# A change to a kernel

A Trainium2 kernel in raw Bass. Each change is traced through the code before it is run; then its result is given, and at the end why.

## The inputs

From the reference program:

~~~python
D_MODEL = 1024
BATCH = 1
SEQ = 512
DEPTH = 1
CHUNK = 64
MIX_WIDTH = D_MODEL
GM_WIDTH = MIX_WIDTH // 2
GM_BLOCK = 128
GM_GROUPS = 4
GM_CH = GM_WIDTH // GM_GROUPS
MLA_HEADS = 8
QK_NOPE = 64
QK_ROPE = 32
QK_DIM = QK_NOPE + QK_ROPE
V_DIM = 64
MLA_WIDTH = MLA_HEADS * V_DIM
Q_LORA = 384
KV_LORA = 256
ROPE_THETA = 10000.0
Q_BLOCK = 128
IN_COLS = 2 * GM_WIDTH + Q_LORA + KV_LORA + QK_ROPE
N_EXPERTS = 64
TOP_K = 8
N_GROUPS = 8
TOPK_GROUPS = 4
EXPERT_FF = 256
SHARED_FF = 256
ROUTED_SCALE = 2.5
EXPERT_BLOCK = 8
EPS = 1e-6
kernel_name = "hybrid_gmlp_mla_moe_adaln_trunk"
_drawn_inputs = setup_inputs
def setup_inputs(seed: int = 0) -> dict:
    key = jax.random.key(seed)
    ks = jax.random.split(key, 32)
    L, D = DEPTH, D_MODEL
    def nrm(k, shape, scale):
        return jax.random.normal(k, shape, dtype=jnp.float32) * scale
    def gain(k, shape):
        return 1.0 + 0.02 * jax.random.normal(k, shape, dtype=jnp.float32)
    offset = jax.random.randint(ks[2], (BATCH, 1), 0, 256, dtype=jnp.int32) * CHUNK
    positions = offset + jnp.arange(SEQ, dtype=jnp.int32)[None, :]
    return {
        "x": nrm(ks[0], (BATCH, SEQ, D), 1.0),
        "c": nrm(ks[1], (BATCH, D), 1.0),
        "positions": positions,
        "norm_mix_g": gain(ks[3], (L, D)),
        "norm_ffn_g": gain(ks[4], (L, D)),
        "w_ada": nrm(ks[5], (L, D, 6 * D), 0.5 * D ** -0.5),
        "b_ada": nrm(ks[6], (L, 6 * D), 0.02),
        "w_in": nrm(ks[7], (L, D, IN_COLS), D ** -0.5),
        "gm_ln_g": gain(ks[8], (L, GM_GROUPS, GM_CH)),
        "gm_ln_b": nrm(ks[9], (L, GM_GROUPS, GM_CH), 0.02),
        "gm_ws": nrm(ks[10], (L, GM_GROUPS, GM_BLOCK, GM_BLOCK), GM_BLOCK ** -0.5),
        "gm_bs": gain(ks[11], (L, GM_GROUPS, GM_BLOCK)),
        "q_a_g": gain(ks[12], (L, Q_LORA)),
        "w_q_up": nrm(ks[13], (L, Q_LORA, MLA_HEADS * QK_DIM), Q_LORA ** -0.5),
        "kv_a_g": gain(ks[14], (L, KV_LORA)),
        "w_kv_up": nrm(ks[15], (L, KV_LORA, MLA_HEADS * (QK_NOPE + V_DIM)), KV_LORA ** -0.5),
        "q_norm_g": gain(ks[16], (L, QK_DIM)),
        "k_norm_g": gain(ks[17], (L, QK_DIM)),
        "out_norm_g": gain(ks[18], (L, MIX_WIDTH)),
        "w_out": nrm(ks[19], (L, MIX_WIDTH, D), MIX_WIDTH ** -0.5),
        "w_router": nrm(ks[20], (L, D, N_EXPERTS), D ** -0.5),
        "router_bias": nrm(ks[21], (L, N_EXPERTS), 0.01),
        "w_exp_gate": nrm(ks[22], (L, N_EXPERTS, D, EXPERT_FF), D ** -0.5),
        "w_exp_up": nrm(ks[23], (L, N_EXPERTS, D, EXPERT_FF), D ** -0.5),
        "w_exp_down": nrm(ks[24], (L, N_EXPERTS, EXPERT_FF, D), EXPERT_FF ** -0.5),
        "w_sh_gate": nrm(ks[25], (L, D, SHARED_FF), D ** -0.5),
        "w_sh_up": nrm(ks[26], (L, D, SHARED_FF), D ** -0.5),
        "w_sh_down": nrm(ks[27], (L, SHARED_FF, D), SHARED_FF ** -0.5),
    }
def setup_inputs(seed=0):
    import zlib
    import numpy as np
    out = dict(_drawn_inputs(seed))
    spreads = {}
    factors = {'norm_mix_g': 4.232,
     'gm_ln_g': 27.906,
     'gm_ln_b': 32.392,
     'gm_bs': 23.117,
     'q_a_g': 8.0,
     'kv_a_g': 4.703,
     'q_norm_g': 5.923,
     'k_norm_g': 8.0,
     'out_norm_g': 3.948,
     'norm_ffn_g': 2.926}
    for name, (base, spread) in spreads.items():
        noise = np.random.default_rng([zlib.crc32(name.encode()), seed]).standard_normal(out[name].shape)
        drawn = base * np.exp(spread * noise) if base else spread * noise
        out[name] = __import__('jax').numpy.asarray(drawn.astype(out[name].dtype))
    for name, factor in factors.items():
        out[name] = (out[name] * factor).astype(out[name].dtype)
    return out
~~~

## The kernel

This version passes the check below. Parts that the changes do not touch are left out, as marked.

~~~python
from contextlib import ExitStack
import numpy as np
import concourse.bass as bass
from concourse import mybir
F32 = mybir.dt.float32
F32R = mybir.dt.float32r
I32 = mybir.dt.int32
ALU = mybir.AluOpType
ACT = mybir.ActivationFunctionType
AX = mybir.AxisListType
P = 128
KB = 1024
# ... lines 13 to 25 left out
def trunk_kernel(nc, a, out):
    S, D = a["x"].shape[1:]
    T = S // P
    C = D // P
    GW = a["gm_ln_g"].shape[1] * a["gm_ln_g"].shape[2]
    GG, GB = a["gm_ws"].shape[1:3]
    QL, KL = a["q_a_g"].shape[1], a["kv_a_g"].shape[1]
    QC, KC = QL // P, KL // P
    QD = a["q_norm_g"].shape[1]
    H = a["w_q_up"].shape[2] // QD
    KVD = a["w_kv_up"].shape[2] // H
# ... lines 37 to 39 left out
    RH = ROPE // 2
    IN = a["w_in"].shape[2]
    LAT = IN - 2 * GW
    NE, _, FF = a["w_exp_gate"].shape[1:]
    FC = FF // P
# ... lines 45 to 53 stand in the diff
    inv_freq = (1.0 / (np.float32(ROPE_THETA) ** (np.arange(0, ROPE, 2, dtype=np.float32) / np.float32(ROPE)))).astype(np.float32)
    h2_dram = nc.dram_tensor("h2_rows", [S, D + NE], F32).ap()
    out_rows = out.rearrange("b s d -> (b s) d")
    with ExitStack() as ctx:
        SLAB = 207 * KB
        ctx.enter_context(nc.sbuf_tensor("slab", [P, SLAB // 4], F32))
        base = nc.sbuf_base - SLAB
        def at(name, kb, shape, dt=F32):
            return nc.alloc_sbuf_tensor_at(name, shape, dt, offset=base + int(kb * KB))
        def sem(name):
            return ctx.enter_context(nc.semaphore(name))
# ... lines 65 to 80 stand in the diff
        w_q = at("w_q_sb", 126, [P, QC, H * QD])
        w_kv = at("w_kv_sb", 135, [P, KC, H * KVD])
        q = at("q_sb", 96, [P, T, H, QD])
        k = at("k_sb", 108, [P, T, H, QD])
# ... lines 85 to 111 left out
        gffn = at("gffn", 124, [P, D])
# ... lines 113 to 135 left out
        HC = C // 2
# ... lines 137 to 163 left out
        place = [186.0]
        def small(name, shape, dt=F32):
            t = at(name, place[0], shape, dt)
            place[0] += -(-int(np.prod(shape[1:])) // 8) / 32
            assert place[0] <= 207, name
            return t
        ident = small("ident", [P, P])
        ones = small("ones", [P, P])
# ... lines 172 to 175 left out
        part = small("part", [P, 1])
        backward = small("backward", [P, T])
        epsc = small("epsc", [P, 1])
# ... lines 179 to 186 stand in the diff
        latss = small("latss", [P, T, 2])
        qkss = small("qkss", [P, 2, T, H])
        oss = small("oss", [P, T, 2])
        xeT_high.append(at("xeT_high1", place[0], [P, C, P], F32R))
        xeT_low.append(at("xeT_low1", place[0] + 4, [P, C, P], F32R))
        ln_g = small("ln_g", [P, GW])
        ln_b = small("ln_b", [P, GW])
        ws_raw = small("ws_raw", [P, GG, GB])
        lsq = at("lsq", place[0], [P, QL])
        ws_low = small("ws_low", [P, GG, GB])
        bsT = small("bsT", [P, GG])
        qa_g = small("qa_g", [P, QC])
        kva_g = small("kva_g", [P, KC])
        qn_g = small("qn_g", [P, QD])
        kn_g = small("kn_g", [P, QD])
# ... lines 202 to 205 left out
        ang = small("ang", [P, T, RH])
        turns = small("turns", [P, T, RH])
        cos = small("cos", [P, T, RH])
        sin = small("sin", [P, T, RH])
# ... lines 210 to 212 left out
        slots = [small(f"slots{i}", [P, 2]) for i in range(4)]
        list_i = small("list_i", [P, 2 * MAXX], I32)
        list_f = small("list_f", [P, 2 * MAXX])
# ... lines 216 to 229 stand in the diff
            "up_mm", "up_ok", "sq_ok", "ssq_ok", "qstd_ok", "ang_ok", "trig_ok", "qk_ok", "qkT_tr", "qkT_ok"))
        (s_mm, nmax_ok, exp_ok, pT_tr, pT_ok, av_mm, o_ok, mix_v, oss_ok, ostd_ok, orstd_ok, mix_ok, mixT_tr, out_mm,
         x1_ok, ss2_ok, std2_ok, h2_ok, st_h2, h2T_tr, h2T_ok, rt_mm, sco_ok, selm_ok, pos_mm, lmat_ok, list_mm,
         list_ok) = (sem(n) for n in (
# ... lines 234 to 236 left out
        flip_set, key_ok, key_tr, found_ok, found_tr, foundT_ok, flip_mm, src_ok, wts_ok, st_w, w_ok = (sem(n) for n in (
            "flip_set", "key_ok", "key_tr", "found_ok", "found_tr", "foundT_ok", "flip_mm", "src_ok", "wts_ok", "st_w", "w_ok"))
        (sgu_mm, ssilu_ok, shw_ok, shT_tr, shT_ok, sd_mm, sh_ok) = (sem(n) for n in (
            "sgu_mm", "ssilu_ok", "shw_ok", "shT_tr", "shT_ok", "sd_mm", "sh_ok"))
        ld_gu = [[sem(f"ld_gu{half}_{i}") for i in range(2)] for half in range(2)]
        ld_d = [sem("ld_d0"), sem("ld_d1")]
        ld_xe = [sem(f"ld_xe{i}") for i in range(4)]
        gu_high_ok = [sem("gu_high0_ok"), sem("gu_high1_ok")]
        gu_low_ok = [sem("gu_low0_ok"), sem("gu_low1_ok")]
        (d_high_ok, d_low_ok, xe_high_ok, xe_low_ok, hwT_high_ok, hwT_low_ok, gu_mm0, st_y, bias_zero, wup_high_ok, wup_ok, latT_low_ok, wout_high_ok, wout_ok, mixT_high_ok, mixT_low_ok) = (sem(n) for n in (
            "d_high_ok", "d_low_ok", "xe_high_ok", "xe_low_ok", "hwT_high_ok", "hwT_low_ok", "gu_mm0", "st_y", "bias_zero", "wup_high_ok", "wup_ok", "latT_low_ok", "wout_high_ok", "wout_ok", "mixT_high_ok", "mixT_low_ok"))
        (oh_ok, idx_mm, idx_ok, xeT_tr, gu_mm, silu_ok, hw_ok, hwT_tr, d_mm,
         oute_ok, st_x, posx_ok) = (sem(n) for n in (
# ... lines 250 to 269 left out
        apart_sem = {"sp": sem("sp_apart"), "pool": sem("pool_apart")}
# ... lines 271 to 281 left out
        def extra_blocks(eng, step):
            eng.wait_ge(list_ok, 2)
            n = eng.value_load(nextra[0:1, 0:1], min_val=0, max_val=MAXX)
            with eng.If(n > 0):
                with eng.Fori(0, n) as i:
# ... lines 287 to 293 stand in the diff
        w_ada_v = a["w_ada"][0].rearrange("(p c) n -> p c n", c=C)
        def bcast(ap, n):
            return ap.rearrange("l n -> (l n)").unsqueeze(0).to_broadcast([P, n])
        lat_cuts = [(n0, min(n0 + BANK, LAT)) for n0 in range(0, LAT, BANK)]
# ... lines 298 to 303 left out
        ups = [(w_q_high[:], w_q_low[:], w_q[:])] + [(w_kv_high[c][:], w_kv_low[:, c], w_kv[:, c]) for c in range(KC)]
        block = ctx.enter_context(nc.Block())
        @block.sync
# ... lines 307 to 337 stand in the diff
            sp.wait_ge(proj_mm, U0 + T)
            sp.dma_start(w_out[:, 0:C // 2], w_out_v[:, 0:C // 2]).then_inc(ld_wout[0], 16)
            sp.dma_start(w_r[:], a["w_router"][0].rearrange("(p c) n -> p c n", c=C)).then_inc(ld["wr"], 16)
            sp.wait_ge(qk_ok, 2)
            sp.dma_start(gffn[:], bcast(a["norm_ffn_g"], D)).then_inc(ld["gffn"], 16)
            for t in range(T - 1):
                sp.wait_ge(h2_ok, t + 1)
                sp.dma_start(h2_dram[t * P:(t + 1) * P, 0:D], h2[:, t]).then_inc(st_h2, 16)
            sp.wait_ge(out_mm, 2 * T)
            for dst, name in ((ws_g, "w_sh_gate"), (ws_u, "w_sh_up")):
                sp.dma_start(dst[:], a[name][0].rearrange("(p c) n -> p c n", c=C)).then_inc(ld["wsh"], 16)
            sp.wait_ge(h2_ok, T)
            sp.dma_start(h2_dram[(T - 1) * P:T * P, 0:D], h2[:, T - 1]).then_inc(st_h2, 16)
            sp.dma_start(ws_d[:], a["w_sh_down"][0].rearrange("(p c) n -> p c n", c=FC)).then_inc(ld["wsd"], 16)
            def load_gate_up(e, i, half):
                for m, w in enumerate(("w_exp_gate", "w_exp_up")):
                    src = a[w][0, bass.ds(e, 1)].rearrange("o (p c) n -> p (o c) n", c=C)[:, half * HC:(half + 1) * HC, :]
                    sp.dma_start(w_gu[half][i][:, m], src).then_inc(ld_gu[half][i], 16)
            def load_down(e, i):
                src = a["w_exp_down"][0, bass.ds(e, 1)].rearrange("o (p c) n -> p (o c) n", c=FC)
                for j in range(FC):
                    sp.dma_start(w_d[i][:, j], src[:, j]).then_inc(ld_d[i], 16)
# ... lines 360 to 384 left out
        def _(pool):
            pool.memset(ones[:], 1.0).then_inc(consts, 1)
            pool.memset(epsc[:], EPS).then_inc(consts, 1)
            pool.wait_ge(consts, 2)
            pool.affine_select(out=ident[:], in_=ones[:], compare_op=ALU.is_equal, fill=0.0, base=0, pattern=[[-1, P]], channel_multiplier=1).then_inc(consts, 1)
            pool.iota(tok[:], pattern=[[P, T]], base=0, channel_multiplier=1, allow_small_or_imprecise_dtypes=True).then_inc(consts, 1)
            for i in range(RH):
                last = pool.memset(freq[:, i:i + 1], float(inv_freq[i]))
            last.then_inc(consts, 1)
            pool.affine_select(out=tri[:], in_=ones[:], compare_op=ALU.is_gt, fill=0.0, base=0, pattern=[[1, P]], channel_multiplier=-1).then_inc(consts, 1)
            pool.affine_select(out=gtri[:], in_=ones[:, 0:N_GROUPS ** 2].rearrange("p (a b) -> p a b", a=N_GROUPS), compare_op=ALU.is_gt, fill=0.0, base=0,
                               pattern=[[1, N_GROUPS], [-1, N_GROUPS]], channel_multiplier=0).then_inc(consts, 1)
# ... lines 397 to 411 stand in the diff
                if n % 2 == 0:
                    pool.wait_ge(ld_wout[i // 2], 16)
                if n == 2:
# ... lines 415 to 420 left out
            pool.affine_select(out=flip[:], in_=ones[:], compare_op=ALU.is_equal, fill=0.0, base=1 - P, pattern=[[1, P]], channel_multiplier=1).then_inc(flip_set, 1)
            pool.iota(eblk[:, 0], pattern=[[0, 3], [1, NE]], base=0, channel_multiplier=0, allow_small_or_imprecise_dtypes=True)
            pool.iota(eblk[:, 1], pattern=[[P, 3], [0, NE]], base=P, channel_multiplier=0, allow_small_or_imprecise_dtypes=True).then_inc(pool_step, 1)
# ... lines 424 to 429 left out
            def scatter(rows, i):
                apart(pool, "pool")
                pool.indirect_dma_start(out_rows, bass.IndirectOffsetOnAxis(ap=rows, axis=0), oute[i][:], None,
                                        bounds_check=last_row, oob_is_err=False, compute_op=ALU.add).then_inc(st_y, 16)
            pool.wait_ge(wts_ok, 1)
            pool.dma_start(h2_dram.rearrange("(t p) d -> p t d", p=P)[:, :, D:D + NE], wts[:]).then_inc(st_w, 16)
# ... lines 436 to 464 left out
        @block.tensor
        def _(pe):
            def three_passes(dst, xh, xl, wh, wl, start, stop):
# ... lines 468 to 531 stand in the diff
                ada_sum(ADA_FIRST + T + t)
            pe.wait_ge(latn_ok, 1)
            pe.wait_ge(proj_ok, V0 + T)
            for c in range(QC + KC):
                for t in range(T):
                    src = lat[:, t, c:QL:QC] if c < QC else lat[:, t, QL + c - QC:QL + KL:KC]
                    last = pe.transpose(bank[2 + c][:, t * P:(t + 1) * P], src, ident[:])
# ... lines 539 to 552 stand in the diff
                        last = three_passes(bank[i % 8][:, 0:n1 - n0], latT_high[:, c0 + c, tokens], latT_low[c0 + c][:, tokens], wh, wl, c == 0, c == cn - 1)
                    last.then_inc(up_mm, 1)
            pe.wait_ge(ld["wu"], 16)
# ... lines 556 to 568 left out
            pe.wait_ge(proj_ok, U0 + T)
            head_transposes(0, q)
            pe.wait_ge(v_ok, 1)
            for g in range(GG):
                pe.matmul(bank[(7, 0, 1, 6)[g]][:], ws_raw[:, g, :], v[:, :, g * P:(g + 1) * P], start=True, stop=True).then_inc(gate_mm, 1)
            head_transposes(1, k)
            pe.wait_ge(qkT_ok, 4 * T)
            pe.wait_ge(gate_ok, GG)
            def scores(i):
# ... lines 578 to 580 left out
                pe.matmul(bank[i % NSB][:, 0:(t + 1) * P], qT[0:QD, hd, t * P:(t + 1) * P], kT[0:QD, hd, 0:(t + 1) * P], start=True, stop=True).then_inc(s_mm, 1)
# ... lines 582 to 707 left out
            pe.wait_ge(ld["wsh"], 32)
# ... lines 709 to 723 left out
            pe.wait_ge(ld["wsd"], 16)
# ... lines 725 to 729 left out
            pe.transpose(bank[1][:, 0:P], found[:], ident[:]).then_inc(found_tr, 1)
# ... lines 731 to 745 left out
            pe.matmul(bank[6][:, 0:2 * MAXX], ones[0:MAXX, :], lmat[0:MAXX], start=True, stop=True).then_inc(list_mm, 1)
# ... lines 747 to 760 left out
                gate_up(0, n, n)
                hidden_T(0, n)
                down(n)
# ... lines 764 to 772 stand in the diff
                (ln_b[:], bcast(a["gm_ln_b"].rearrange("l g c -> l (g c)"), GW)),
                (bsT[:], a["gm_bs"].rearrange("l g t -> t (l g)")),
                (qa_g[:], a["q_a_g"].rearrange("l (p c) -> p (l c)", c=QC)),
                (kva_g[:], a["kv_a_g"].rearrange("l (p c) -> p (l c)", c=KC)),
                (qn_g[:], bcast(a["q_norm_g"], QD)),
                (kn_g[:], bcast(a["k_norm_g"], QD)),
                (on_g[:], a["out_norm_g"].rearrange("l (p c) -> p (l c)", c=C)),
                (rbias[:], bcast(a["router_bias"], NE)),
            ]
# ... lines 782 to 814 stand in the diff
            act.wait_ge(lrstd_ok, 1)
            for t in range(T):
                for s, (n0, n1) in enumerate(((0, QL), (QL, QL + KL))):
                    last = act.activation(lat[:, t, n0:n1], lat[:, t, n0:n1], ACT.Copy, scale=latss[:, t, s:s + 1])
            last.then_inc(latn_ok, 1)
            act.wait_ge(ld["wq"], 32)
            act.wait_ge(proj_mm, V0)
            for high, _, whole in ups:
                act.copy(high, whole).then_inc(wup_high_ok, 1)
            def gelu(dst, i, t):
                act.wait_ge(proj_mm, i + 1)
                act.activation(dst[:, t, :], bank[2 + i % 4][:, 0:GW], ACT.Gelu).then_inc(proj_ok, 1)
            for t in range(T):
                gelu(v, V0 + t, t)
                copy_mod(ADA_FIRST + T + t)
            for c in range(QC + KC):
                act.wait_ge(latT_tr, c + 1)
# ... lines 832 to 838 stand in the diff
            act.wait_ge(kpe_ok, T)
            HH = H // 2
            for t in range(T):
                for m in range(4):
                    i = 4 * t + m
                    act.wait_ge(up_mm, i + 1)
                    if m < 2:
                        act.copy(q[:, t, m * HH:(m + 1) * HH, :], bank[i % 8][:, 0:HH * QD].rearrange("p (h d) -> p h d", h=HH)).then_inc(up_ok, 1)
                    else:
                        src = bank[i % 8][:].rearrange("p (h d) -> p h d", h=HH)
                        act.copy(k[:, t, (m - 2) * HH:(m - 1) * HH, 0:NOPE], src[:, :, 0:NOPE])
                        act.copy(vv[:, t, (m - 2) * HH:(m - 1) * HH, :], src[:, :, NOPE:KVD]).then_inc(up_ok, 1)
                for s, z in enumerate((q, k)):
# ... lines 852 to 854 left out
                    act.activation(sq[:, s], z[:, t], ACT.Square).then_inc(sq_ok, 1)
            act.wait_ge(ssq_ok, 2 * T)
            act.activation(qkss[:], qkss[:], ACT.Sqrt, bias=epsc[:], scale=1.0 / QD).then_inc(qstd_ok, 1)
            act.wait_ge(g1_ok, 1)
            for t in range(T):
                gelu(u, U0 + t, t)
            for i in range(4 * T):
# ... lines 862 to 864 left out
                if s and r == 0:
                    act.wait_ge(gate_ok, GG)
                act.copy((qT, kT)[s][0:QD, half * 4:half * 4 + 4, t * P:(t + 1) * P], bank[2 + i % 4][0:QD, :].rearrange("p (h n) -> p h n", h=4)).then_inc(qkT_ok, 1)
            def exponential(i):
# ... lines 869 to 872 left out
                act.activation(prob[i % NPB][:, 0:(t + 1) * P], bank[i % NSB][:, 0:(t + 1) * P], ACT.Exp, bias=nmax[:, t, hd:hd + 1],
                               accum_out=den[:, t, hd:hd + 1]).then_inc(exp_ok, 1)
            def prob_copy(i):
# ... lines 876 to 879 left out
                act.copy(probT[i % NPB][:, 0:(t + 1) * P], bank[NSB + i % NTB][:, 0:(t + 1) * P]).then_inc(pT_ok, 1)
# ... lines 881 to 886 left out
            act.activation(oss[:], oss[:], ACT.Sqrt, bias=epsc[:], scale=1.0 / GW).then_inc(ostd_ok, 1)
# ... lines 888 to 891 left out
            for c in range(C):
                act.wait_ge(mixT_tr, c + 1)
                act.activation(mixT_high[:, c, :], bank[c % 6][:], ACT.Copy, scale=on_g[:, c:c + 1]).then_inc(mixT_high_ok, 1)
# ... lines 895 to 999 left out
        def _(dve):
            steps = [0]
            def link(ins):
# ... lines 1003 to 1010 stand in the diff
            link(dve.tensor_tensor(ang[:], posf[:].unsqueeze(2).to_broadcast([P, T, RH]), freq[:].unsqueeze(1).to_broadcast([P, T, RH]), ALU.mult))
            link(dve.tensor_scalar(turns[:], ang[:], float(1.0 / (2 * np.pi)), MAGIC, ALU.mult, ALU.add))
            link(dve.tensor_scalar(turns[:], turns[:], -MAGIC, None, ALU.add))
            for piece in TWO_PI:
                link(dve.scalar_tensor_tensor(ang[:], turns[:], -piece, ang[:], ALU.mult, ALU.add))
# ... lines 1016 to 1069 stand in the diff
            for c in range(QC + KC):
                dve.wait_ge(latT_ok, c + 1)
                gain = qa_g[:, c:c + 1] if c < QC else kva_g[:, c - QC:c - QC + 1]
                dve.scalar_tensor_tensor(latT_low[c][:], bank[2 + c][:], gain, latT_high[:, c, :].bitcast(F32), ALU.mult, ALU.subtract).then_inc(latT_low_ok, 1)
            for t in range(T):
                dve.wait_ge(proj_ok, V0 + t + 1)
# ... lines 1076 to 1083 left out
            dve.wait_ge(ld["small"], 16 * NSMALL)
# ... lines 1085 to 1090 left out
            dve.tensor_tensor(v[:], v[:], ln_b[:].unsqueeze(1).to_broadcast([P, T, GW]), ALU.add).then_inc(v_ok, 1)
            link(dve.tensor_scalar(qn_g[:], qn_g[:], scale, None, ALU.mult))
            for i in range(2 * T):
                t, s = divmod(i, 2)
                dve.wait_ge(sq_ok, i + 1)
                dve.tensor_reduce(qkss[:, s, t, :], sq[:, s], AX.X, ALU.add).then_inc(ssq_ok, 1)
            dve.wait_ge(qstd_ok, 1)
            link(dve.reciprocal(qkss[:], qkss[:]))
            dve.wait_ge(trig_ok, 2)
            dve.wait_ge(ssq_ok, 2 * T)
            for s, (z, gain) in enumerate(((q, qn_g), (k, kn_g))):
# ... lines 1102 to 1115 left out
                dve.tensor_tensor(z2, rt[2][:], rt[3][:], ALU.add).then_inc(qk_ok, 1)
                dve.wait_ge(qk_ok, s + 1)
            dve.wait_ge(proj_ok, U0 + T)
            for g in range(GG):
                dve.wait_ge(gate_mm, g + 1)
                dve.scalar_tensor_tensor(mixed[:, :, g * P:(g + 1) * P], bank[(7, 0, 1, 6)[g]][:].rearrange("p (t n) -> p t n", t=T), bsT[:, g:g + 1],
                                         u[:, :, g * P:(g + 1) * P], ALU.add, ALU.mult).then_inc(gate_ok, 1)
# ... lines 1123 to 1127 left out
            def outputs(t):
                dve.wait_ge(av_mm, (t + 1) * H)
                link(dve.reciprocal(den[:, t, :], den[:, t, :]))
                dve.tensor_tensor(mixed[:, t, GW:D].rearrange("p (h d) -> p h d", h=H), bank[6 + t % 2][:].rearrange("p (h d) -> p h d", h=H),
                                  den[:, t, :].unsqueeze(2).to_broadcast([P, H, VD]), ALU.mult).then_inc(o_ok, 1)
# ... lines 1133 to 1139 left out
            dve.wait_ge(gate_ok, GG)
# ... lines 1141 to 1146 left out
            dve.reciprocal(oss[:], oss[:]).then_inc(orstd_ok, 1)
            dve.wait_ge(orstd_ok, 1)
            for t in range(T):
                last = dve.tensor_scalar(mixed[:, t, 0:GW], mixed[:, t, 0:GW], oss[:, t, 0:1], None, ALU.mult)
            last.then_inc(mix_v, 1)
            for c in range(C):
# ... lines 1153 to 1159 stand in the diff
                for m in range(2):
                    i = 2 * t + m
                    cols = slice(m * BANK, (m + 1) * BANK)
                    dve.wait_ge(out_mm, i + 1)
                    dve.tensor_tensor(xtmp[:, cols], bank[i % 4][:], mod[:, GATE1, cols], ALU.mult).then_inc(x1_ok, 1)
                    dve.wait_ge(x1_ok, i + 1)
                    link(dve.tensor_tensor(x[:, t, cols], x[:, t, cols], xtmp[:, cols], ALU.add))
                dve.tensor_tensor_reduce(h2[:, t], x[:, t], x[:, t], 1.0, 0.0, ALU.mult, ALU.add, ss[:, t:t + 1]).then_inc(ss2_ok, 1)
            def norm2(t):
# ... lines 1169 to 1171 left out
                dve.tensor_tensor(h2[:, t], h2[:, t], mod[:, SH2], ALU.add).then_inc(h2_ok, 1)
# ... lines 1173 to 1205 left out
            dve.tensor_tensor(keys[:].rearrange("p s h e -> p h s e"), selm[:].rearrange("p (h s) e -> p h s e", h=2),
                              backward[:].rearrange("p (h s) -> p h s", h=2).unsqueeze(3).to_broadcast([P, 2, 2, NE]), ALU.mult).then_inc(key_ok, 1)
# ... lines 1208 to 1210 left out
            dve.scalar_tensor_tensor(wts[:], comb[:], ROUTED_SCALE, wsum[:].unsqueeze(2).to_broadcast([P, T, NE]), ALU.mult, ALU.mult).then_inc(wts_ok, 1)
# ... lines 1212 to 1271 left out
            for r in range(P // 8):
                best = found[:, 8 * r:8 * r + 8]
                now = bank[0][:, 0:2 * P] if r == 0 else left[:]
                ins = dve.max(best, now)
# ... lines 1276 to 1299 left out
            pos = bank[6][:, 0:T * NE].rearrange("p (t e) -> p t e", t=T)
# ... lines 1301 to 1378 left out
~~~

## The check

Each version is built for the chip and then run in the instruction-level simulator with its race detector on. The run must end, and the outputs must be finite and agree with the reference within bounds. A version can fail by a data race, a semaphore race, a deadlock, NaN or inf, wrong values, a read of memory that it has not written, or a refusal by the build. The simulator fills memory that was never written with NaN and refuses most reads of bytes that still belong to an earlier tile.

## Change 1, to the kernel above

~~~diff
--- before.py
+++ after.py
@@ -45,9 +45,8 @@
     EG = NE // N_GROUPS
     BANK = 512
     ADA = a["w_ada"].shape[2] // BANK
-    ADA_PE = (0, 2)
-    ADA_DVE = tuple(j for j in range(ADA) if j not in ADA_PE)
     ADA_FIRST = 4
+    HK = C // 2
     MAXX = 32
     NSMALL = 9
     scale = float(QD) ** -0.5
@@ -65,16 +64,17 @@
         bank = [ctx.enter_context(nc.psum_tensor(f"bank{i}", [P, BANK], F32)) for i in range(8)]
         x = at("x_sb", 0, [P, T, D])
         mod = at("mod_rows", 16, [P, 6, D])
-        SH1, G1, GATE1, SH2, G2, GATE2 = range(6)
+        GATE1, SH2, G2, GATE2 = 2, 3, 4, 5
         w_u = at("w_u_sb", 40, [P, C, GW])
         w_v = at("w_v_sb", 56, [P, C, GW])
         w_lat = at("w_lat_sb", 72, [P, C, LAT])
-        ada_w = [at(f"ada_w{i}", kb, [P, C, BANK]) for i, kb in enumerate((94, 110, 167, 40))]
+        ada_w = [at(f"ada_w{i}", kb, [P, C, BANK]) for i, kb in enumerate((94, 110, 40))]
         h = at("h_sb", 126, [P, T, D])
         hT = at("hT", 143, [P, C, S])
-        cbc = at("cbc", 159, [P, C, P])
-        gmix = at("gmix", 163, [P, D])
-        bias0 = [at(f"bias0_{i}", 163 + 2 * i, [P, BANK]) for i in range(2)]
+        first_w = [at(f"first_w{i}", kb, [P, HK, D]) for i, kb in enumerate((94, 110, 167, 40))]
+        acc_sh1 = at("acc_sh1", 159, [P, D])
+        acc_g1 = at("acc_g1", 28, [P, D])
+        bias0 = [at(f"bias0_{i}", kb, [P, BANK]) for i, kb in enumerate((163, 165, 16))]
         u = at("u_sb", 159, [P, T, GW])
         v = at("v_sb", 167, [P, T, GW])
         lat = at("lat_sb", 175, [P, T, LAT])
@@ -179,8 +179,7 @@
         freq = small("freq", [P, RH])
         cT = small("cT", [P, C])
         cact = small("cact", [P, C])
-        b_ada = small("b_ada_rows", [P, BANK])
-        acc = [small(f"ada_acc{i}", [P, BANK]) for i in range(2)]
+        acc = [small(f"ada_acc{i}", [P, BANK]) for i in range(3)]
         ss = small("ss", [P, T])
         lnst = small("lnst", [P, T * GG, 6])
         lnmv = small("lnmv", [P, T * GG, 2])
@@ -216,14 +215,18 @@
         nextra = small("nextra", [P, 1], I32)
         cnt = small("cnt", [P, NE])
         posx = small("posx", [P, T])
-        ld = {n: sem("ld_" + n) for n in ("x", "c", "bada", "pos", "gmix", "gffn", "small", "ws", "wlat", "wv", "wu", "wq", "wr", "wsh", "wsd")}
-        ld_ada = [sem(f"ld_ada{i}") for i in range(4)]
+        gmix_col = small("gmix_col", [P, C])
+        b_col = [small("b_sh1_col", [P, C]), small("b_g1_col", [P, C])]
+        sh1_col = small("sh1_col", [P, C])
+        g1_col = small("g1_col", [P, C])
+        ld = {n: sem("ld_" + n) for n in ("x", "c", "pos", "gmix", "gffn", "small", "ws", "wlat", "wv", "wu", "wq", "wr", "wsh", "wsd")}
+        ld_ada = [sem(f"ld_ada{i}") for i in range(3)]
+        ld_first = [ld_ada[0], ld_ada[1], sem("ld_first2"), ld_ada[2], sem("ld_first3")]
         ld_wout = [sem("ld_wout0"), sem("ld_wout1")]
-        ld_bias = [sem("ld_bias0"), sem("ld_bias1")]
-        (consts, dve_step, pool_step, silu_c, cbc_ok, ada_pe, ada_dve, acc_ok, ada_mm, mod_ok, g1_ok,
-         g2_ok, ss_ok, std_ok, h_ok, hT_tr, hT_ok, wsT_tr, wsT_ok, proj_mm, proj_ok) = (sem(n) for n in (
-            "consts", "dve_step", "pool_step", "silu_c", "cbc_ok", "ada_pe", "ada_dve", "acc_ok", "ada_mm",
-            "mod_ok", "g1_ok", "g2_ok", "ss_ok", "std_ok", "h_ok", "hT_tr", "hT_ok", "wsT_tr", "wsT_ok", "proj_mm", "proj_ok"))
+        (consts, dve_step, pool_step, silu_c, rs_ok, col_ok, col_mm, ada_dve, acc_ok, ada_mm, mod_ok, g1_ok,
+         g2_ok, ss_ok, std_ok, h_ok, hT_tr, hT_raw, hT_ok, wsT_tr, wsT_ok, proj_mm, proj_ok) = (sem(n) for n in (
+            "consts", "dve_step", "pool_step", "silu_c", "rs_ok", "col_ok", "col_mm", "ada_dve", "acc_ok", "ada_mm",
+            "mod_ok", "g1_ok", "g2_ok", "ss_ok", "std_ok", "h_ok", "hT_tr", "hT_raw", "hT_ok", "wsT_tr", "wsT_ok", "proj_mm", "proj_ok"))
         (stats_ok, vstats_ok, vstd_ok, lstd_ok, lrstd_ok, latn_ok, latT_tr, latT_ok, v_ok, gate_mm, gate_ok, kpe_ok, up_mm, up_ok, sq_ok,
          ssq_ok, qstd_ok, ang_ok, trig_ok, qk_ok, qkT_tr, qkT_ok) = (sem(n) for n in (
             "stats_ok", "vstats_ok", "vstd_ok", "lstd_ok", "lrstd_ok", "latn_ok", "latT_tr", "latT_ok", "v_ok", "gate_mm", "gate_ok", "kpe_ok",
@@ -287,7 +290,8 @@
                     step(i)
             return n
         def ada_buffer(j):
-            return (j, 16) if j < ADA_FIRST else (j % 2, 16 * (j // 2))
+            n = j - ADA_FIRST
+            return n % 3, 32 * (n // 3 + 1) + 16
         def shared_banks(t):
             return ((3, 2), (3, 2), (4, 5), (4, 5))[t]
         x_dram = a["x"].rearrange("b (t p) d -> p (b t) d", p=P)
@@ -307,31 +311,31 @@
         def _(sp):
             sp.dma_start(cT[:], a["c"].rearrange("b (p c) -> p (b c)", c=C)).then_inc(ld["c"], 16)
             w_in_v = a["w_in"][0].rearrange("(p c) n -> p c n", c=C)
-            for j in range(ADA):
+            for n in range(ADA_FIRST):
+                s, k0 = divmod(n, 2)
+                src = w_ada_v[:, k0 * HK:(k0 + 1) * HK, s * D:(s + 1) * D]
+                if n < ADA_FIRST - 1:
+                    sp.dma_start(first_w[n][:], src).then_inc(ld_first[n], 16)
+                else:
+                    for c in range(0, HK, 2):
+                        sp.dma_start(first_w[n][:, c:c + 2], src[:, c:c + 2]).then_inc(ld_first[n + c // 2], 16)
+                if n == 0:
+                    sp.dma_start(x[:], x_dram).then_inc(ld["x"], 16)
+            sp.dma_start(w_lat[:], w_in_v[:, :, 2 * GW:]).then_inc(ld["wlat"], 16)
+            sp.wait_ge(bias_zero, 1)
+            for j in range(ADA_FIRST, ADA):
                 i, _ = ada_buffer(j)
-                if j >= ADA_FIRST:
-                    before = j - ADA_FIRST if j < ADA_FIRST + 2 else j - 2
-                    if before in ADA_PE:
-                        sp.wait_ge(ada_pe, ADA_PE.index(before) + 1)
-                    else:
-                        sp.wait_ge(ada_dve, ADA_DVE.index(before) + 1)
+                sp.wait_ge(ada_dve, (1, 2, 4)[i] if j < ADA_FIRST + 3 else j - 2)
                 sp.dma_start(ada_w[i][:], w_ada_v[:, :, j * BANK:(j + 1) * BANK]).then_inc(ld_ada[i], 16)
-                if j == 1:
-                    sp.dma_start(x[:], x_dram).then_inc(ld["x"], 16)
-                if j == ADA_FIRST - 1:
-                    sp.dma_start(w_lat[:], w_in_v[:, :, 2 * GW:]).then_inc(ld["wlat"], 16)
-                if j == ADA_FIRST + 1:
-                    sp.wait_ge(bias_zero, 1)
-                for b in {ADA_FIRST + 1: (ADA_FIRST, ADA_FIRST + 1)}.get(j, (j,) if j > ADA_FIRST + 1 else ()):
-                    sp.dma_start(bias0[b % 2][0:1, :], a["b_ada"][:, b * BANK:(b + 1) * BANK]).then_inc(ld_bias[b % 2], 16)
-                if j == ADA_FIRST + 1:
+                sp.dma_start(bias0[i][0:1, :], a["b_ada"][:, j * BANK:(j + 1) * BANK]).then_inc(ld_ada[i], 16)
+                if j == ADA_FIRST + 2:
                     sp.dma_start(w_v[:], w_in_v[:, :, GW:2 * GW]).then_inc(ld["wv"], 16)
-                    sp.wait_ge(ada_dve, 2)
-                    sp.dma_start(w_u[:], w_in_v[:, :, 0:GW]).then_inc(ld["wu"], 16)
                 if j == ADA_FIRST + 4:
                     sp.wait_ge(hT_tr, 2 * T)
                     sp.dma_start(w_q[:], a["w_q_up"][0].rearrange("(p c) n -> p c n", c=QC)).then_inc(ld["wq"], 16)
                     sp.dma_start(w_kv[:], a["w_kv_up"][0].rearrange("(p c) n -> p c n", c=KC)).then_inc(ld["wq"], 16)
+            sp.wait_ge(ada_dve, ADA)
+            sp.dma_start(w_u[:], w_in_v[:, :, 0:GW]).then_inc(ld["wu"], 16)
             w_out_v = a["w_out"][0].rearrange("(p c) n -> p c n", c=C)
             sp.wait_ge(up_mm, 4 * T)
             sp.dma_start(w_out[:, C // 2:C], w_out_v[:, C // 2:C]).then_inc(ld_wout[1], 16)
@@ -397,15 +401,15 @@
             pool.iota(iota[:], pattern=[[1, P]], base=0, channel_multiplier=0, allow_small_or_imprecise_dtypes=True).then_inc(consts, 1)
             pool.iota(backward[:], pattern=[[-P, T]], base=int(LAST), channel_multiplier=-1, allow_small_or_imprecise_dtypes=True).then_inc(consts, 1)
             pool.iota(part[:], pattern=[[0, 1]], base=0, channel_multiplier=1, allow_small_or_imprecise_dtypes=True).then_inc(consts, 1)
+            pool.memset(bias0[0][:], 0.0)
+            pool.memset(bias0[1][:], 0.0)
+            pool.memset(bias0[2][:], 0.0).then_inc(bias_zero, 1)
             pool.wait_ge(ld["ws"], 16)
             pool.affine_select(out=ws_low[:], in_=ws_raw[:], compare_op=ALU.is_ge, fill=0.0, base=0, pattern=[[0, GG], [-1, GB]], channel_multiplier=1).then_inc(consts, 1)
-            pool.wait_ge(g1_ok, 1)
-            pool.memset(bias0[0][:], 0.0)
-            pool.memset(bias0[1][:], 0.0).then_inc(bias_zero, 1)
             for t in range(T):
                 pool.wait_ge(proj_ok, (t + 1) * NL)
                 if t == 0:
-                    pool.wait_ge(ada_dve, len(ADA_DVE))
+                    pool.wait_ge(ada_dve, ADA)
                 pool.tensor_copy(k[:, t, :, NOPE:QD], lat[:, t, QL + KL:LAT].unsqueeze(1).to_broadcast([P, H, ROPE])).then_inc(kpe_ok, 1)
             pool.wait_ge(up_mm, 4 * T)
             for n, i in enumerate((2, 3, 0, 1)):
@@ -468,64 +472,55 @@
                 pe.matmul(dst, xh, wh, start=start, stop=False)
                 pe.matmul(dst, xh, wl, start=False, stop=False)
                 return pe.matmul(dst, xl, wh, start=False, stop=stop)
-            def bias_row(j):
-                pe.matmul(bank[j % 2][:], ident[0:ADA, j:j + 1].to_broadcast([ADA, P]), b_ada[0:ADA, :], start=False, stop=True).then_inc(ada_mm, 1)
-            pe.wait_ge(consts, 3)
-            pe.wait_ge(cbc_ok, 1)
-            pe.wait_ge(ld["bada"], 16)
+            def column_sums(s):
+                acc_s = (acc_sh1, acc_g1)[s]
+                pe.wait_ge(col_ok, s + 1)
+                for c in range(C):
+                    last = pe.matmul(bank[s][:, c:c + 1], acc_s[:, c::C], ones[:, 0:1], start=True, stop=True)
+                last.then_inc(col_mm, 1)
             def ada_sum(j):
-                n = ADA_DVE.index(j)
+                n = j - ADA_FIRST
                 pe.wait_ge(acc_ok, n + 1)
-                if j >= 2:
-                    pe.wait_ge(mod_ok, j - 1)
-                if j < ADA_FIRST:
-                    pe.matmul(bank[j % 2][:], ones[:], acc[n % 2][:], start=True, stop=False)
-                    bias_row(j)
-                else:
-                    pe.matmul(bank[j % 2][:], ones[:], acc[n % 2][:], start=True, stop=True).then_inc(ada_mm, 1)
-            for j in range(ADA_FIRST):
-                if j == 2:
-                    pe.wait_ge(consts, 11)
-                    for g in range(GG):
-                        last = pe.transpose(bank[2][:, g * GB:(g + 1) * GB], ws_low[:, g, :], ident[:])
-                    last.then_inc(wsT_tr, 1)
-                if j in ADA_DVE:
-                    ada_sum(j)
-                    continue
-                buf, loads = ada_buffer(j)
-                pe.wait_ge(ld_ada[buf], loads)
-                if j >= 2:
-                    pe.wait_ge(mod_ok, j - 1)
-                for c in range(C):
-                    last = pe.matmul(bank[j % 2][:], cbc[:, c, :], ada_w[buf][:, c, :], start=(c == 0), stop=False)
-                last.then_inc(ada_pe, 1)
-                bias_row(j)
+                if n >= 2:
+                    pe.wait_ge(mod_ok, n - 1)
+                pe.matmul(bank[j % 2][:], ones[:], acc[n % 3][:], start=True, stop=True).then_inc(ada_mm, 1)
             def h_transposes(t):
                 pe.wait_ge(h_ok, t + 1)
                 for half in range(2):
                     i = 2 * t + half
-                    if i >= 2:
-                        pe.wait_ge(hT_ok, i - 1)
+                    if i >= 4:
+                        pe.wait_ge(hT_raw, i - 3)
                     for c4 in range(4):
-                        last = pe.transpose(bank[6 + half][:, c4 * P:(c4 + 1) * P], h[:, t, half * 4 + c4::C], ident[:])
+                        last = pe.transpose(bank[4 + i % 4][:, c4 * P:(c4 + 1) * P], h[:, t, half * 4 + c4::C], ident[:])
                     last.then_inc(hT_tr, 1)
             def projection(i, t, w, n0, n1):
                 if i >= 4:
                     pe.wait_ge(proj_ok, i - 3)
                 for c in range(C):
+                    if i == 0:
+                        pe.wait_ge(hT_ok, c + 1)
                     last = pe.matmul(bank[2 + i % 4][:, 0:n1 - n0], hT[:, c, t * P:(t + 1) * P], w[:, c, n0:n1], start=(c == 0), stop=(c == C - 1))
                 last.then_inc(proj_mm, 1)
+            pe.wait_ge(consts, 3)
             h_transposes(0)
             h_transposes(1)
+            column_sums(0)
+            h_transposes(2)
+            h_transposes(3)
+            column_sums(1)
             pe.wait_ge(ld["wlat"], 16)
-            pe.wait_ge(wsT_ok, 1)
-            for t in range(T):
-                pe.wait_ge(hT_ok, 2 * t + 2)
+            pe.wait_ge(hT_raw, 2 * T)
+            for t in range(T):
                 for m, (n0, n1) in enumerate(lat_cuts):
                     projection(t * NL + m, t, w_lat, n0, n1)
-                if t + 2 < T:
-                    h_transposes(t + 2)
-                ada_sum(ADA_FIRST + t)
+                    if t and m == 0:
+                        ada_sum(ADA_FIRST + t - 1)
+                if t == 2:
+                    pe.wait_ge(consts, 11)
+                    for g in range(GG):
+                        last = pe.transpose(bank[6][:, g * GB:(g + 1) * GB], ws_low[:, g, :], ident[:])
+                    last.then_inc(wsT_tr, 1)
+            ada_sum(ADA_FIRST + T - 1)
             pe.wait_ge(ld["wv"], 16)
             for t in range(T):
                 projection(V0 + t, t, w_v, 0, GW)
@@ -539,14 +534,15 @@
                 last.then_inc(latT_tr, 1)
             pe.wait_ge(wup_ok, 1 + KC)
             pe.wait_ge(latT_low_ok, QC + KC)
-            pe.wait_ge(mod_ok, ADA)
-            HQ, HK = H // 2 * QD, H // 2 * KVD
+            pe.wait_ge(mod_ok, ADA - ADA_FIRST)
+            pe.wait_ge(wsT_ok, 1)
+            HQ, HV = H // 2 * QD, H // 2 * KVD
             for t in range(T):
                 for m in range(4):
                     i = 4 * t + m
                     if i >= 8:
                         pe.wait_ge(up_ok, i - 7)
-                    c0, cn, n0, n1 = (0, QC, m * HQ, (m + 1) * HQ) if m < 2 else (QC, KC, (m - 2) * HK, (m - 1) * HK)
+                    c0, cn, n0, n1 = (0, QC, m * HQ, (m + 1) * HQ) if m < 2 else (QC, KC, (m - 2) * HV, (m - 1) * HV)
                     tokens = slice(t * P, (t + 1) * P)
                     for c in range(cn):
                         wh, wl = (w_q_high[:, c, n0:n1], w_q_low[:, c, n0:n1]) if m < 2 else (w_kv_high[c][:, n0:n1], w_kv_low[:, c, n0:n1])
@@ -764,9 +760,40 @@
             extra_blocks(pe, extra)
         @block.scalar
         def _(act):
-            act.dma_start(b_ada[0:ADA, :], a["b_ada"].rearrange("l (j n) -> (l j) n", n=BANK)).then_inc(ld["bada"], 16)
             act.dma_start(posi[:], a["positions"].rearrange("b (t p) -> p (b t)", p=P), allow_slow_non_contiguous=True).then_inc(ld["pos"], 16)
-            act.dma_start(gmix[:], bcast(a["norm_mix_g"], D)).then_inc(ld["gmix"], 16)
+            act.dma_start(gmix_col[:], a["norm_mix_g"].rearrange("l (p c) -> p (l c)", c=C)).then_inc(ld["gmix"], 16)
+            for s in range(2):
+                act.dma_start(b_col[s][:], a["b_ada"][:, s * D:(s + 1) * D].rearrange("l (p c) -> p (l c)", c=C)).then_inc(ld["gmix"], 16)
+            act.wait_ge(ld["c"], 16)
+            act.activation(cact[:], cT[:], ACT.Silu).then_inc(silu_c, 1)
+            def copy_mod(j):
+                act.wait_ge(ada_mm, j - ADA_FIRST + 1)
+                act.copy(mod[:, j // 2, j % 2 * BANK:(j % 2 + 1) * BANK], bank[j % 2][:]).then_inc(mod_ok, 1)
+            act.wait_ge(ld["x"], 16)
+            for t in range(T):
+                last = act.activation(h[:, t], x[:, t], ACT.Square, accum_out=ss[:, t:t + 1])
+            last.then_inc(ss_ok, 1)
+            act.wait_ge(ss_ok, 1)
+            act.wait_ge(consts, 2)
+            act.activation(ss[:], ss[:], ACT.Sqrt, bias=epsc[:], scale=1.0 / D).then_inc(std_ok, 1)
+            act.wait_ge(rs_ok, 1)
+            def normed(t):
+                act.activation(h[:, t], x[:, t], ACT.Copy, scale=ss[:, t:t + 1]).then_inc(h_ok, 1)
+            def hT_copy(t):
+                for half in range(2):
+                    act.wait_ge(hT_tr, 2 * t + half + 1)
+                    act.copy(hT[:, half * 4:half * 4 + 4, t * P:(t + 1) * P], bank[4 + (2 * t + half) % 4][:].rearrange("p (c n) -> p c n", c=4)).then_inc(hT_raw, 1)
+            normed(0)
+            normed(1)
+            normed(2)
+            hT_copy(0)
+            normed(3)
+            hT_copy(1)
+            hT_copy(2)
+            hT_copy(3)
+            act.wait_ge(ang_ok, 1)
+            act.activation(sin[:], ang[:], ACT.Sin).then_inc(trig_ok, 1)
+            act.activation(cos[:], turns[:], ACT.Sin).then_inc(trig_ok, 1)
             act.dma_start(ws_raw[:], a["gm_ws"].rearrange("l g t s -> t (l g) s")).then_inc(ld["ws"], 16)
             smalls = [
                 (ln_g[:], bcast(a["gm_ln_g"].rearrange("l g c -> l (g c)"), GW)),
@@ -782,33 +809,14 @@
             assert len(smalls) == NSMALL
             for dst, src in smalls:
                 act.dma_start(dst, src, allow_slow_non_contiguous=True).then_inc(ld["small"], 16)
-            act.wait_ge(ld["c"], 16)
-            act.activation(cact[:], cT[:], ACT.Silu).then_inc(silu_c, 1)
-            act.wait_ge(ang_ok, 1)
-            act.activation(sin[:], ang[:], ACT.Sin).then_inc(trig_ok, 1)
-            act.activation(cos[:], turns[:], ACT.Sin).then_inc(trig_ok, 1)
-            def copy_mod(j):
-                act.wait_ge(ada_mm, j + 1)
-                act.copy(mod[:, j // 2, j % 2 * BANK:(j % 2 + 1) * BANK], bank[j % 2][:]).then_inc(mod_ok, 1)
-            act.wait_ge(ss_ok, 1)
-            act.wait_ge(consts, 2)
-            act.activation(ss[:], ss[:], ACT.Sqrt, bias=epsc[:], scale=1.0 / D).then_inc(std_ok, 1)
-            for j in range(ADA_FIRST):
-                copy_mod(j)
-            def hT_copy(t):
-                for half in range(2):
-                    act.wait_ge(hT_tr, 2 * t + half + 1)
-                    act.copy(hT[:, half * 4:half * 4 + 4, t * P:(t + 1) * P], bank[6 + half][:].rearrange("p (c n) -> p c n", c=4)).then_inc(hT_ok, 1)
-            hT_copy(0)
-            hT_copy(1)
             for t in range(T):
                 for m, (n0, n1) in enumerate(lat_cuts):
                     i = t * NL + m
                     act.wait_ge(proj_mm, i + 1)
                     act.copy(lat[:, t, n0:n1], bank[2 + i % 4][:, 0:n1 - n0]).then_inc(proj_ok, 1)
-                if t + 2 < T:
-                    hT_copy(t + 2)
-                copy_mod(ADA_FIRST + t)
+                    if t and m == 0:
+                        copy_mod(ADA_FIRST + t - 1)
+            copy_mod(ADA_FIRST + T - 1)
             act.wait_ge(stats_ok, 1)
             act.activation(latss[:, :, 0], latss[:, :, 0], ACT.Sqrt, bias=epsc[:], scale=1.0 / QL).then_inc(lstd_ok, 1)
             act.activation(latss[:, :, 1], latss[:, :, 1], ACT.Sqrt, bias=epsc[:], scale=1.0 / KL).then_inc(lstd_ok, 1)
@@ -832,7 +840,7 @@
                 gain = qa_g[:, c:c + 1] if c < QC else kva_g[:, c - QC:c - QC + 1]
                 if c == 0:
                     act.wait_ge(ld["small"], 16 * NSMALL)
-                    act.wait_ge(ada_dve, len(ADA_DVE))
+                    act.wait_ge(ada_dve, ADA)
                 act.activation(latT_high[:, c, :], bank[2 + c][:], ACT.Copy, scale=gain).then_inc(latT_ok, 1)
             act.wait_ge(vstats_ok, 1)
             act.activation(lnmv[:, :, 1], lnmv[:, :, 1], ACT.Sqrt, bias=epsc[:]).then_inc(vstd_ok, 1)
@@ -1003,8 +1011,27 @@
                 steps[0] += 1
                 ins.then_inc(dve_step, 1)
                 dve.wait_ge(dve_step, steps[0])
+            def first_block(n):
+                s, k0 = divmod(n, 2)
+                acc_s, w = (acc_sh1, acc_g1)[s], first_w[n]
+                for c in range(HK):
+                    kc = k0 * HK + c
+                    if n < ADA_FIRST - 1 and c == 0:
+                        dve.wait_ge(ld_first[n], 16)
+                    elif n == ADA_FIRST - 1 and c % 2 == 0:
+                        dve.wait_ge(ld_first[n + c // 2], 16)
+                    if kc == 0:
+                        ins = dve.tensor_scalar(acc_s[:], w[:, c, :], cact[:, kc:kc + 1], None, ALU.mult)
+                    else:
+                        ins = dve.scalar_tensor_tensor(acc_s[:], w[:, c, :], cact[:, kc:kc + 1], acc_s[:], ALU.mult, ALU.add)
+                    if kc < C - 1:
+                        link(ins)
+                if k0:
+                    ins.then_inc(col_ok, 1)
+                    dve.wait_ge(col_ok, s + 1)
+                dve.engine_nop().then_inc(ada_dve, 1)
             dve.wait_ge(silu_c, 1)
-            dve.tensor_copy(cbc[:], cact[:].unsqueeze(2).to_broadcast([P, C, P])).then_inc(cbc_ok, 1)
+            first_block(0)
             dve.wait_ge(ld["pos"], 16)
             dve.wait_ge(consts, 5)
             link(dve.tensor_copy(posf[:], posi[:]))
@@ -1016,54 +1043,54 @@
             link(dve.tensor_scalar(ang[:], ang[:], PI_BELOW, -PI_BELOW, ALU.min, ALU.max))
             link(dve.scalar_tensor_tensor(turns[:], ang[:], -1.0, ang[:], ALU.mult, ALU.max))
             dve.tensor_scalar(turns[:], turns[:], -1.0, float(np.pi / 2), ALU.mult, ALU.add).then_inc(ang_ok, 1)
+            dve.wait_ge(std_ok, 1)
+            dve.reciprocal(ss[:], ss[:]).then_inc(rs_ok, 1)
+            for n in range(1, ADA_FIRST):
+                first_block(n)
+            dve.wait_ge(ld["gmix"], 48)
+            dve.wait_ge(col_mm, 1)
+            dve.tensor_tensor(sh1_col[:], bank[0][:, 0:C], b_col[0][:], ALU.add)
+            dve.wait_ge(col_mm, 2)
+            link(dve.tensor_tensor(g1_col[:], bank[1][:, 0:C], b_col[1][:], ALU.add))
+            dve.scalar_tensor_tensor(g1_col[:], g1_col[:], 1.0, gmix_col[:], ALU.add, ALU.mult).then_inc(g1_ok, 1)
+            dve.wait_ge(g1_ok, 1)
+            dve.wait_ge(hT_raw, 2 * T)
+            for c in range(C):
+                dve.tensor_scalar(hT[:, c, :], hT[:, c, :], g1_col[:, c:c + 1], sh1_col[:, c:c + 1], ALU.mult, ALU.add).then_inc(hT_ok, 1)
             def ada_block(j):
-                n = ADA_DVE.index(j)
+                n = j - ADA_FIRST
                 buf, loads = ada_buffer(j)
                 dve.wait_ge(ld_ada[buf], loads)
-                if n >= 2:
-                    dve.wait_ge(ada_mm, ADA_DVE[n - 2] + 1)
+                if n >= 3:
+                    dve.wait_ge(ada_mm, n - 2)
                 w = ada_w[buf]
-                if j < ADA_FIRST:
-                    link(dve.tensor_scalar(acc[n % 2][:], w[:, 0, :], cact[:, 0:1], None, ALU.mult))
-                else:
-                    dve.wait_ge(ld_bias[j % 2], 16 * ((j - ADA_FIRST) // 2 + 1))
-                    link(dve.scalar_tensor_tensor(acc[n % 2][:], w[:, 0, :], cact[:, 0:1], bias0[j % 2][:], ALU.mult, ALU.add))
+                link(dve.scalar_tensor_tensor(acc[n % 3][:], w[:, 0, :], cact[:, 0:1], bias0[buf][:], ALU.mult, ALU.add))
                 for c in range(1, C):
-                    ins = dve.scalar_tensor_tensor(acc[n % 2][:], w[:, c, :], cact[:, c:c + 1], acc[n % 2][:], ALU.mult, ALU.add)
+                    ins = dve.scalar_tensor_tensor(acc[n % 3][:], w[:, c, :], cact[:, c:c + 1], acc[n % 3][:], ALU.mult, ALU.add)
                     if c < C - 1:
                         link(ins)
                 ins.then_inc(acc_ok, 1)
                 dve.wait_ge(acc_ok, n + 1)
                 dve.engine_nop().then_inc(ada_dve, 1)
-            ada_block(1)
-            dve.wait_ge(ld["x"], 16)
-            for t in range(T):
-                last = dve.tensor_tensor_reduce(h[:, t], x[:, t], x[:, t], 1.0, 0.0, ALU.mult, ALU.add, ss[:, t:t + 1])
-            last.then_inc(ss_ok, 1)
-            dve.wait_ge(std_ok, 1)
-            link(dve.reciprocal(ss[:], ss[:]))
-            dve.wait_ge(wsT_tr, 1)
-            dve.tensor_copy(ws_raw[:], bank[2][:].rearrange("p (g n) -> p g n", g=GG)).then_inc(wsT_ok, 1)
-            ada_block(3)
-            dve.wait_ge(mod_ok, ADA_FIRST)
-            dve.wait_ge(ld["gmix"], 16)
-            dve.scalar_tensor_tensor(mod[:, G1], mod[:, G1], 1.0, gmix[:], ALU.add, ALU.mult).then_inc(g1_ok, 1)
-            dve.wait_ge(g1_ok, 1)
-            for t in range(T):
-                link(dve.scalar_tensor_tensor(h[:, t], x[:, t], ss[:, t:t + 1], mod[:, G1], ALU.mult, ALU.mult))
-                dve.tensor_tensor(h[:, t], h[:, t], mod[:, SH1], ALU.add).then_inc(h_ok, 1)
-            for t in range(T):
-                ada_block(ADA_FIRST + t)
+            def lat_sums(t):
                 dve.wait_ge(proj_ok, NL * (t + 1))
                 link(dve.tensor_tensor_reduce(lsq[:, 0:QL], lat[:, t, 0:QL], lat[:, t, 0:QL], 1.0, 0.0, ALU.mult, ALU.add, latss[:, t, 0:1]))
                 last = dve.tensor_tensor_reduce(lsq[:, 0:KL], lat[:, t, QL:QL + KL], lat[:, t, QL:QL + KL], 1.0, 0.0, ALU.mult, ALU.add, latss[:, t, 1:2])
                 if t < T - 1:
                     link(last)
-            last.then_inc(stats_ok, 1)
+                else:
+                    last.then_inc(stats_ok, 1)
+            ada_block(ADA_FIRST)
+            for t in range(T):
+                ada_block(ADA_FIRST + 1 + t)
+                lat_sums(t)
+                if t == 2:
+                    dve.wait_ge(wsT_tr, 1)
+                    dve.tensor_copy(ws_raw[:], bank[6][:].rearrange("p (g n) -> p g n", g=GG)).then_inc(wsT_ok, 1)
             dve.wait_ge(lstd_ok, 2)
             dve.reciprocal(latss[:], latss[:]).then_inc(lrstd_ok, 1)
-            for t in range(T):
-                ada_block(ADA_FIRST + T + t)
+            for j in range(ADA_FIRST + T + 1, ADA):
+                ada_block(j)
             for i, (high, low, whole) in enumerate(ups):
                 dve.wait_ge(wup_high_ok, i + 1)
                 dve.tensor_tensor(low, whole, high.bitcast(F32), ALU.subtract).then_inc(wup_ok, 1)
@@ -1153,7 +1180,7 @@
                 dve.wait_ge(mixT_high_ok, c + 1)
                 dve.scalar_tensor_tensor(mixT_low[:, c, :], bank[c % 6][:], on_g[:, c:c + 1], mixT_high[:, c, :].bitcast(F32), ALU.mult, ALU.subtract).then_inc(mixT_low_ok, 1)
             dve.wait_ge(ld["gffn"], 16)
-            dve.wait_ge(mod_ok, ADA)
+            dve.wait_ge(mod_ok, ADA - ADA_FIRST)
             dve.scalar_tensor_tensor(mod[:, G2], mod[:, G2], 1.0, gffn[:], ALU.add, ALU.mult).then_inc(g2_ok, 1)
             dve.wait_ge(g2_ok, 1)
             def residual(t):
~~~

### Trace

1. The hunks, in order.
- Constants: `ADA_PE` and `ADA_DVE` go; `HK = C // 2` = 4.
- Memory map: `ada_w` has three buffers at 94, 110 and 40. New are `first_w` (94, 110, 167, 40), `acc_sh1` (159), `acc_g1` (28) and a third `bias0` (16). `cbc` and `gmix` go.
- Small tensors: `b_ada` goes, `acc` becomes three, and five [P, 8] columns are added.
- Semaphores: `ld_first`, `rs_ok`, `col_ok`, `col_mm`, `hT_raw`; several are removed.
- `ada_buffer`: n % 3, with 48, 80, 112 as counts.
- sync: first-weight loads, then ada loads, with `w_u` last.
- gpsimd: `bias0` memsets move earlier.
- tensor: column sums, transposes on banks 4 to 7, and the `ws_low` transposes move into the latent projection loop on bank 6.
- `HK` is renamed `HV` there.
- scalar: Square, normalisation, raw `hT` copies; the `ws_raw` load comes later.
- vector: `first_block`, modulation on `hT`, `lat_sums`, and the copy of bank 6 into `ws_raw`.

2. Space and semaphores. `b_ada` gives back 2 KiB, the third `acc` takes 2 KiB, and five columns take 32 bytes each, so growth is 160 bytes; part of the list is left out, so no total can be formed. Semaphores removed: `bada`, one `ld_ada`, two `ld_bias`, `cbc_ok`, `ada_pe`. Added: `ld_first2`, `ld_first3`, `rs_ok`, `col_ok`, `col_mm`, `hT_raw`. The net is zero.

3. Load counts. `first_w[0]` raises `ld_ada[0]` to 16, `first_w[1]` raises `ld_ada[1]`, and `first_w[3]` splits over `ld_ada[2]` and `ld_first3`. Each ada load adds two increments of 16. For j = 4, n = 0, the wait is 48 = 16 + 32. For j = 7 it is 80, and for j = 11, n = 7, buffer 1, it is 112. Is a buffer refilled early? j = 4, 5, 6 wait `ada_dve` 1, 2, 4, so `first_block` 0, 1 and 3 are done. j = 7 waits 5, which is block 4, the last user of buffer 0; j = 11 waits 9, block 8, the last user of buffer 1. Four first blocks and eight ada blocks make 12 = `ADA`, which `w_u`, gpsimd and scalar wait for. These counts close.

4. Aliases of the new large tensors. `acc_g1` at 28 is row 3 of `mod`, first written by `copy_mod(6)`; that needs `ada_mm` 3, whose DVE blocks come after `dve.wait_ge(col_mm, 2)`. `acc_sh1` at 159 lies under `u`, written much later. `first_w[2]` at 167 to 183 lies under `v` and `lat`; `lat` is first written after `hT_ok`, which DVE raises after `first_block(3)`. `bias0[2]` at 16 is in row 0 of `mod`, no longer written by `copy_mod`. Some other placements are left out and not judged.

5. Column sums. `acc_s[:, c::C]` as the stationary operand against `ones[:, 0:1]` gives partition p, column c = the sum for feature p * C + c. `b_col`, `gmix_col` and `h[:, t, half * 4 + c4::C]` use that same order. Each `start=True` matmul clears written-bits over the bank but leaves other columns' data, as the Trainium skill's PSUM page says, and nothing accumulates, so eight separate starts are sound. `ones` and `ident` are covered by `consts` 3.

6. The h path. Transposes i = 0 to 3 use banks 4 to 7; i = 4 waits `hT_raw` 1 and i = 7 waits 4. Scalar runs `normed(0..2)`, `hT_copy(0)`, `normed(3)`, then the rest. PE sits at `column_sums(0)` until DVE finishes `first_block(1)`, and DVE there needs only loads and `std_ok`, which scalar raises first. There is no cycle. DVE modulates `hT` after `hT_raw` 8 and `g1_ok`; PE waits `hT_ok` c + 1 within projection 0.

7. Ada order. Block n = 3 (j = 7) waits `ada_mm` 1, raised by `ada_sum(4)` after the first projection of t = 1. Scalar frees mod banks with `copy_mod(4)` at the same point. Block j = 8 waits `ada_mm` 2, from t = 2. `acc[n % 3]` is reused three blocks on, after sum n - 3. This also closes without a cycle.

8. The moved `ws_low` work. `ws_low` is written by gpsimd after `pool.wait_ge(ld["ws"], 16)` and counted as `consts` 11. PE now reads it at `if t == 2:`, after the projections of token blocks 0, 1 and 2. Bank 6 is free by `pe.wait_ge(hT_raw, 2 * T)`. Its next printed user, the latent transpose c = 4, follows `latn_ok`, which follows `lrstd_ok` and so the DVE copy. Bank 6 closes. Does anything touch the bytes of `ws_low` before that read?

9. The allocation answers. `lsq = at("lsq", place[0], [P, QL])` comes directly before `ws_low = small("ws_low", [P, GG, GB])`, and `at` does not advance `place[0]`. Both start at the same byte. `lsq` covers 384 * 4 = 1536 bytes and `ws_low` 4 * 128 * 4 = 2048 bytes, so `lsq` overlies groups 0, 1 and 2. `lsq` is the elementwise output of both `tensor_tensor_reduce` instructions in `lat_sums`.

10. Order before the change: DVE waited `wsT_tr`, copied bank 2, and only later reached the sums into `lsq`. So `ws_low` was dead by then.

11. Order after it. DVE runs `ada_block(4)`, `ada_block(5)`, `lat_sums(0)`, `ada_block(6)`, `lat_sums(1)`, `ada_block(7)`, `lat_sums(2)`, and only then `dve.wait_ge(wsT_tr, 1)`. `lat_sums(0)` waits `proj_ok` 2 (NL = 2, cuts 0 to 512 and 512 to 672). Those increments come from scalar's first two copies of `lat`. PE's transposes come after projection 5.

12. Is there an indirect edge that puts the transposes before `lat_sums(0)`? `lat_sums(0)` needs proj 0 and 1, copied by scalar, and blocks 4 and 5, which need no `ada_mm`. None depends on `wsT_tr` or `consts` 11. `ada_block(7)` needs `ada_mm` 1, from t = 1, still before the transposes. In the other direction, DVE does not wait for the gpsimd write: its printed waits on `consts` in this stretch stop at 5. So the DVE write of `lsq` and the gpsimd write of `ws_low` are unordered, and so are the writes of `lat_sums(2)` (after `proj_ok` 6) and the PE transposes. The Trainium skill describes the engines as independent processors joined only by semaphores, so nothing else orders these accesses.

13. Consequence for the values: if gpsimd finishes first, as is likely since its load is issued before scalar's `lat` copies, then squares of `lat` replace three groups of spatial weights before PE transposes them. If it finishes later, it still meets the later sums. Whatever the timing, conflicting accesses lack an order.

14. Weighing. Loads, buffers, column layout, banks and waits close on the printed lines. The `lsq`/`ws_low` overlap does not: the transposes moved behind sums that reuse their source. Corrupt gate weights would follow, but the unordered pair is present on every schedule and the race detector meets it as the writes happen. The forecast is a data race, with wrong values as the lesser possibility.

Verdict before the run: it fails with a data race (chance of passing: 4 in 100).

### Result

The version failed with a data race.

~~~text
RaceCondition: Single-core race (core 0)
WRITE(lsq_203) without proper synchronization with prior op WRITE(ws_low_204) which is Pool instruction #34, but this WRITE is only synchronized with Pool instructions through #33.
Prior Instruction I-586 :  PL TensorScalarAffineSelect wait:S[ld_ws]>=16 out=[dt.float32@ws_low_204_set:[[512, 128], [1, 512]]] in=[R[Pool_zero], dt.float32@ws_raw_202_set:[[512, 128], [1, 512]]] base=0 pattern=[[0, 4], [-1, 128]] channel_multiplier=1 compare_op=AluOpType.is_ge fill_value=nan  update:S[consts]++1
Current Instruction I-4292 : DVE TENSOR_TENSOR_REDUCE wait:S[proj_ok]>=2 out=[dt.float32@lsq_203_set:[[384, 128], [1, 384]], dt.float32@latss_195_set:[[8, 128], [1, 1]]] in=[dt.float32@lat_sb_70_set:[[2688, 128], [1, 384]], dt.float32@lat_sb_70_set:[[2688, 128], [1, 384]], 0, 1] isa_opcode=174 verify=True op_name=TENSOR_TENSOR_REDUCE rd1_en=True subdim=0 shape=CustomDveShape.TTSS imm2=0.0 row=1 perf_max=0 stateful=False 
~~~

## Trying a fix

Steps 9 to 12 found this: I-4292, the first `lsq` write on DVE after `proj_ok` 2, meets Pool #34, I-586, writing `ws_low`, while DVE is ordered only through #33. The repair must give `lsq` bytes dead during the sums; those of `acc_sh1` qualify.

~~~diff
--- before.py
+++ after.py
@@ -192,5 +192,5 @@
         ln_b = small("ln_b", [P, GW])
         ws_raw = small("ws_raw", [P, GG, GB])
-        lsq = at("lsq", place[0], [P, QL])
+        lsq = at("lsq", 159, [P, QL])
         ws_low = small("ws_low", [P, GG, GB])
         bsT = small("bsT", [P, GG])
~~~

`lsq` then covers 159 to 160.5, clear of `hT` below and `bias0` from 163. DVE passes `col_mm` 2 first, so PE has finished with `acc_sh1`; scalar waits `stats_ok` before writing `u`. The small-tensor total and all counts stay the same. The risk is a left-out tile at 159 that is live during the sums, or a later fault that the early stop hid. Neither appears in the printed code. Chance of passing: 85 in 100.

The patched version passed the check.

The run confirms that the reported pair is gone and no other fault stopped the simulator; the patched version was not run on a chip. The patch cures the fault: `lsq` shares no bytes with `ws_low`, and nothing printed of the change is given up. "The repair must give `lsq` bytes" is too narrow: transposing and waiting `wsT_tr` before `lat_sums(0)` would also order the accesses, at the cost of the move.

## Why change 1 failed

Two engines' accesses to the same bytes, at least one of them a write, need a semaphore path between them. That rule rests on the Trainium skill's overview, which has the engines run in parallel and synchronize only through semaphores.

In the old kernel PE raised `wsT_tr` only after `pe.wait_ge(consts, 11)`, so DVE's single wait on it put the sums behind both the Pool write and the PE read.

A chip is exposed too: a sum landing between the Pool write and the transposes overwrites weights (not run).

The trace in hindsight. The forecast of the trace was right, by the true cause: steps 9 to 12 decided it, and step 12 names the reported pair.

Step 6 is false in "needs only loads and `std_ok`": DVE also passes `silu_c` 1 and `consts` 5 before `col_ok` 1; both are raised independently, so no cycle appears.

Step 13 is false in "If it finishes later, it still meets the later sums": `lat_sums(2)` needs no `consts` 11, and `lat_sums(3)` follows `wsT_tr`, so a Pool write after `lat_sums(2)` leaves the weights whole. Step 14's "Corrupt gate weights would follow" is thus schedule-dependent.

The patched version's pass shows that the counts and waits of steps 3, 6 and 7 let the simulator finish.

To carry over. When a change delays a semaphore wait past other work on the same engine, list the tensors that work reads or writes and look for bytes shared with the data the wait protected, through `at(...)` aliases too. Where one of two such accesses is a write, check that another edge still orders them.
